# A change to a kernel

A Trainium2 kernel in Tile. Each change is traced through the code before it is run; then its result is given, and at the end why.

## The inputs

From the reference program:

~~~python
D_MODEL = 2048
BATCH = 1
SEQ = 256
DEPTH = 1
DIFF_WIDTH = D_MODEL // 2
SB_WIDTH = D_MODEL - DIFF_WIDTH
DIFF_QK_DIM = 64
DIFF_V_DIM = 2 * DIFF_QK_DIM
DIFF_HEADS = DIFF_WIDTH // DIFF_V_DIM
SB_HEAD_DIM = 128
SB_HEADS = SB_WIDTH // SB_HEAD_DIM
D_FF = 4 * D_MODEL
ROPE_THETA = 500000.0
ROPE_FRACTION_DEN = 4
BLOCK_Q = 128
NORM_EPS = 1e-6
NEG_INF = -1e30
PROJ_SPLITS = (
    2 * DIFF_HEADS * DIFF_QK_DIM,
    2 * DIFF_HEADS * DIFF_QK_DIM,
    DIFF_HEADS * DIFF_V_DIM,
    SB_HEADS * SB_HEAD_DIM,
    SB_HEADS * SB_HEAD_DIM,
    SB_HEADS * SB_HEAD_DIM,
)
PROJ_WIDTH = sum(PROJ_SPLITS)
kernel_name = "hymba_diff_stickbreaking_hybrid"
_first_inputs = setup_inputs
_narrow_inputs = setup_inputs
_drawn_inputs = setup_inputs
def setup_inputs(seed: int = 0) -> dict:
    key = jax.random.key(seed)
    ks = jax.random.split(key, 16)
    f32 = jnp.float32
    def normal(k, shape, scale):
        return jax.random.normal(k, shape, f32) * scale
    return {
        "x": normal(ks[0], (BATCH, SEQ, D_MODEL), 1.0),
        "ln1": 1.0 + normal(ks[1], (DEPTH, D_MODEL), 0.02),
        "w_in": normal(ks[2], (DEPTH, D_MODEL, PROJ_WIDTH), D_MODEL ** -0.5),
        "lambda_q1": normal(ks[3], (DEPTH, DIFF_QK_DIM), 0.1),
        "lambda_k1": normal(ks[4], (DEPTH, DIFF_QK_DIM), 0.1),
        "lambda_q2": normal(ks[5], (DEPTH, DIFF_QK_DIM), 0.1),
        "lambda_k2": normal(ks[6], (DEPTH, DIFF_QK_DIM), 0.1),
        "diff_head_norm": 1.0 + normal(ks[7], (DEPTH, DIFF_V_DIM), 0.02),
        "sb_head_norm": 1.0 + normal(ks[8], (DEPTH, SB_HEAD_DIM), 0.02),
        "w_out": normal(ks[9], (DEPTH, DIFF_WIDTH + SB_WIDTH, D_MODEL), (DIFF_WIDTH + SB_WIDTH) ** -0.5),
        "ln2": 1.0 + normal(ks[10], (DEPTH, D_MODEL), 0.02),
        "w_mlp_in": normal(ks[11], (DEPTH, D_MODEL, D_FF), D_MODEL ** -0.5),
        "w_mlp_out": normal(ks[12], (DEPTH, D_FF, D_MODEL), 0.2 * D_FF ** -0.5),
        "ln_f": 1.0 + normal(ks[13], (D_MODEL,), 0.02),
    }
def setup_inputs(seed=0):
    import zlib
    import numpy as np
    out = dict(_first_inputs(seed))
    spreads = {}
    factors = {'ln1': 2.785,
     'lambda_q1': 4.798,
     'lambda_k1': 3.482,
     'lambda_q2': 8.0,
     'diff_head_norm': 6.236,
     'sb_head_norm': 5.155,
     'ln2': 8.0,
     'ln_f': 2.775}
    for name, (base, spread) in spreads.items():
        noise = np.random.default_rng([zlib.crc32(name.encode()), seed]).standard_normal(out[name].shape)
        drawn = base * np.exp(spread * noise) if base else spread * noise
        out[name] = jnp.asarray(drawn.astype(out[name].dtype))
    for name, factor in factors.items():
        out[name] = (out[name] * factor).astype(out[name].dtype)
    return out
def setup_inputs(seed=0):
    out = dict(_narrow_inputs(seed))
    wider = {'lambda_q2': 12.0, 'diff_head_norm': 3.85, 'sb_head_norm': 3.8, 'ln_f': 3.12}
    for name, times in wider.items():
        mean = out[name].mean()
        out[name] = (mean + times * (out[name] - mean)).astype(out[name].dtype)
    return out
def setup_inputs(seed=0):
    import zlib
    import numpy as np
    out = dict(_drawn_inputs(seed))
    spreads = {}
    factors = {'lambda_q2': 6.33}
    for name, (base, spread) in spreads.items():
        noise = np.random.default_rng([zlib.crc32(name.encode()), seed]).standard_normal(out[name].shape)
        drawn = base * np.exp(spread * noise) if base else spread * noise
        out[name] = jnp.asarray(drawn.astype(out[name].dtype))
    for name, factor in factors.items():
        out[name] = (out[name] * factor).astype(out[name].dtype)
    return out
~~~

## The kernel

This version passes the check below.

~~~python
import math
from collections import deque
from contextlib import ExitStack
import concourse.bass as bass
import concourse.tile as tile
from concourse import mybir
from concourse.masks import make_identity
from concourse._compat import with_exitstack
F32 = mybir.dt.float32
F32R = mybir.dt.float32r
BF16 = mybir.dt.bfloat16
AF = mybir.ActivationFunctionType
ALU = mybir.AluOpType
AX = mybir.AxisListType
PSUM = bass.MemoryType.PSUM
P = 128
S = 256
D = 2048
DFF = 4 * D
NT = S // P
KT = D // P
NB = 512
CK = 4
HK = 2
HG = 4
EPS = 1e-6
TINY = 1e-36
NEG = -1e30
BIG = 2.0 ** 95
FMAX = 3.4028235e38
LN_IN = 2.0 ** -32
LN_OUT = -16.0 * math.log(2.0)
LAM_INIT = 0.8 - 0.6 * math.exp(-0.3 * 0)
W_BUFS = 3
S_BUFS = 4
START_ORDER = "x0 c0 x1 c1 m0 x2 c2 m1 c3 x3 m2 x4 c4 m3 c5 x5 m4 x6 c6 m5 c7 x7 m6"
WARM0, WARM1 = 5, 4
AHEAD = 3
@with_exitstack
def tile_hybrid_layer(
    ctx: ExitStack,
    tc: tile.TileContext,
    x: bass.AP,
    ln1: bass.AP,
    w_in: bass.AP,
    lambda_q1: bass.AP,
    lambda_k1: bass.AP,
    lambda_q2: bass.AP,
    lambda_k2: bass.AP,
    diff_head_norm: bass.AP,
    sb_head_norm: bass.AP,
    w_out: bass.AP,
    ln2: bass.AP,
    w_mlp_in: bass.AP,
    w_mlp_out: bass.AP,
    ln_f: bass.AP,
    rope: bass.AP,
    out: bass.AP,
):
    nc = tc.nc
    nc.scalar.preload_act_table_set("natural_log_exp_and_others")
    cpool = ctx.enter_context(tc.tile_pool(name="cpool", bufs=1))
    wpool = ctx.enter_context(tc.tile_pool(name="wpool", bufs=W_BUFS))
    spool = ctx.enter_context(tc.tile_pool(name="spool", bufs=S_BUFS))
    apool = ctx.enter_context(tc.tile_pool(name="apool", bufs=16))
    tiny = ctx.enter_context(tc.tile_pool(name="tiny", bufs=4))
    x_v = x[0].rearrange("(t p) c -> p t c", p=P)
    xt = [cpool.tile([P, NT, NB], F32, tag=f"x{nb}", name=f"x{nb}") for nb in range(4)]
    rows1 = cpool.tile([KT, P], F32, name="rows1")
    rows2 = cpool.tile([KT + 2, P], F32, name="rows2")
    lamv = cpool.tile([P, 4, 64], F32, name="lamv")
    rope_t = cpool.tile([P, NT, 2, 16], F32, name="rope_t")
    def small_loads():
        nc.sync.dma_start(rows2[0:KT, :], ln2[0].rearrange("(k p) -> k p", p=P))
        nc.sync.dma_start(rows2[KT:KT + 1, :], diff_head_norm)
        nc.sync.dma_start(rows2[KT + 1:KT + 2, :], sb_head_norm)
        nc.sync.dma_start(rope_t, rope)
        for i, l in enumerate((lambda_q1, lambda_k1, lambda_q2, lambda_k2)):
            nc.sync.dma_start(lamv[:, i, :], l[0].partition_broadcast(P))
    idle = cpool.tile([P, NB], BF16, name="idle")
    nc.vector.memset(idle, 0.0)
    ident = cpool.tile([P, P], F32, name="ident")
    make_identity(nc, ident)
    one_c = cpool.tile([P, 1], F32, name="one_c")
    nc.vector.memset(one_c, 1.0)
    eps_c = cpool.tile([P, 1], F32, name="eps_c")
    nc.vector.memset(eps_c, EPS * LN_IN)
    lnout_c = cpool.tile([P, 1], F32, name="lnout_c")
    nc.vector.memset(lnout_c, LN_OUT)
    three_c = cpool.tile([P, 1], F32, name="three_c")
    nc.vector.memset(three_c, 3.0)
    dmask = cpool.tile([P, 2 * P], F32, name="dmask")
    smask = cpool.tile([P, 2 * P], F32, name="smask")
    nc.gpsimd.memset(dmask, 0.0)
    nc.gpsimd.memset(smask, 0.0)
    for seg in (0, 1):
        for mask, base in ((dmask, 0), (smask, -1)):
            sl = mask[:, seg * P:(seg + 1) * P]
            nc.gpsimd.affine_select(out=sl, in_=sl, compare_op=ALU.is_ge, fill=NEG,
                                    base=base, pattern=[[-1, P]], channel_multiplier=1)
    def rsqrt_mean(ss, n, width, name, r, eps=EPS, most=FMAX):
        v = tiny.tile([P, n], F32, tag=f"v{n}", name=f"v_{name}")
        nc.vector.tensor_scalar(v, ss, 1.0 / width, eps, op0=ALU.mult, op1=ALU.add)
        nc.vector.tensor_scalar(v, v, TINY, BIG, op0=ALU.max, op1=ALU.min)
        lv = tiny.tile([P, n], F32, tag=f"lv{n}", name=f"lv_{name}")
        nc.scalar.activation(lv, v, AF.Ln, scale=LN_IN)
        r0 = tiny.tile([P, n], F32, tag=f"r0{n}", name=f"r0_{name}")
        nc.scalar.activation(r0, lv, AF.Exp, scale=-0.5, bias=lnout_c)
        a = tiny.tile([P, n], F32, tag=f"a{n}", name=f"a_{name}")
        nc.vector.scalar_tensor_tensor(a, v, -0.5, r0, op0=ALU.mult, op1=ALU.mult)
        nc.vector.tensor_tensor(a, a, r0, op=ALU.mult)
        nc.vector.scalar_tensor_tensor(a, a, 1.5, r0, op0=ALU.add, op1=ALU.mult)
        nc.vector.scalar_tensor_tensor(r, ss, most, a, op0=ALU.is_le, op1=ALU.mult)
    def split_pair(dst, ps, g, per_kt):
        if per_kt:
            for j in range(HK):
                nc.scalar.activation(dst[:, j, 0, :], ps[:, j * S:(j + 1) * S], AF.Copy, scale=g[:, j:j + 1])
            for j in range(HK):
                nc.vector.scalar_tensor_tensor(dst[:, j, 1, :], ps[:, j * S:(j + 1) * S], g[:, j:j + 1],
                                               dst[:, j, 0, :].bitcast(F32),
                                               op0=ALU.mult, op1=ALU.subtract)
        else:
            pv = ps.rearrange("p (k s) -> p k s", k=HK)
            nc.scalar.activation(dst[:, :, 0, :], pv, AF.Copy, scale=g)
            nc.vector.scalar_tensor_tensor(dst[:, :, 1, :], pv, g,
                                           dst[:, :, 0, :].bitcast(F32),
                                           op0=ALU.mult, op1=ALU.subtract)
    jobs = []
    chunks = []
    def add_chunk(view, products, after=None, pools=None):
        c = len(chunks)
        chunks.append(view)
        nh = CK // HK
        for h in range(nh):
            jobs.append((c, h, products, after if h == nh - 1 else None, pools))
    wt = {}
    sp = {}
    mlp = {"n": 0}
    state = {"dma": 0, "conv": 0, "job": 0, "ahead": AHEAD}
    def issue_dma():
        c = state["dma"]
        if c < len(chunks):
            pool = mlp["w"] if "w" in mlp and c % 2 else wpool
            t = pool.tile([P, CK, NB], F32, tag="w", name=f"w{c}")
            if c == 0:
                for h in range(2):
                    cs = slice(h * S, (h + 1) * S)
                    nc.sync.dma_start(xt[0][:, :, cs], x_v[:, :, cs])
                    if h == 0:
                        nc.sync.dma_start(rows1, ln1[0].rearrange("(k p) -> k p", p=P))
                    nc.sync.dma_start(t[:, h * HK:(h + 1) * HK, :], chunks[0][:, h * HK:(h + 1) * HK, :])
            else:
                if c < len(xt):
                    nc.sync.dma_start(xt[c], x_v[:, :, c * NB:(c + 1) * NB])
                step = HK if c == 1 else CK
                for k in range(0, CK, step):
                    ks = slice(k, k + step)
                    nc.sync.dma_start(t[:, ks, :], chunks[c][:, ks, :])
            if c == 3:
                small_loads()
            wt[c] = t
            state["dma"] += 1
    def issue_conv():
        i = state["conv"]
        if i >= len(jobs):
            return
        c, h, _, _, pools = jobs[i]
        state["conv"] += 1
        if c is None:
            return
        w = wt[c][:, h * HK:(h + 1) * HK, :]
        pool = mlp["split"] if "split" in mlp and i % 3 == 2 else spool
        ph, pl = pools or ((pool, "wh"), (pool, "wl"))
        wh = ph[0].tile([P, HK, NB], F32R, tag=ph[1], name=f"wh{i}")
        for j in (range(HK) if i == 0 else (slice(0, HK),)):
            state["wh"] = nc.scalar.copy(wh[:, j], w[:, j])
        wl = pl[0].tile([P, HK, NB], F32R, tag=pl[1], name=f"wl{i}")
        for j in (range(HK) if i == 0 else (slice(0, HK),)):
            state["wl"] = nc.vector.tensor_tensor(wl[:, j], w[:, j], wh[:, j].bitcast(F32), op=ALU.subtract)
        sp[i] = (wh, wl)
        if h == CK // HK - 1:
            del wt[c]
            issue_dma()
    side = deque()
    hooks = {}
    def tick(n=2):
        for task in list(side)[:n]:
            try:
                next(task)
            except StopIteration:
                side.remove(task)
    def run_jobs(upto, nside=3):
        while state["job"] < upto:
            i = state["job"]
            if i in hooks:
                hooks[i]()
            while state["conv"] < min(i + 1 + state["ahead"], len(jobs)):
                issue_conv()
            c, h, products, after, _ = jobs[i]
            products(h, *sp.pop(i, (None, None)))
            if after is not None:
                after()
            tick(nside)
            if n_proj <= i < n_out0:
                tick(nside)
            state["job"] += 1
    def products_acc(get_acc, act, k0, first, last):
        def f(h, wh, wl):
            acc = get_acc()
            for j in range(HK):
                kt = k0 + h * HK + j
                a = act(kt)
                for t in range(NT):
                    st = slice(t * P, (t + 1) * P)
                    s0 = first and h == 0 and j == 0
                    s1 = last and h == CK // HK - 1 and j == HK - 1
                    nc.tensor.matmul(acc[t], a[:, 0, st], wh[:, j, :], start=s0, stop=False)
                    nc.tensor.matmul(acc[t], a[:, 0, st], wl[:, j, :], start=False, stop=False)
                    state["mm"] = nc.tensor.matmul(acc[t], a[:, 1, st], wh[:, j, :], start=False, stop=s1)
        return f
    xs = [None] * (KT // HK)
    mixT = [None] * (KT // HK)
    def act_xs(kt):
        return xs[kt // HK][:, kt % HK]
    def act_mix(kt):
        while mixT[kt // HK] is None:
            tick()
        return mixT[kt // HK][:, kt % HK]
    ps_acc = ctx.enter_context(tc.tile_pool(name="ps_acc", bufs=4, space=PSUM))
    ps_tp = ctx.enter_context(tc.tile_pool(name="ps_tp", bufs=1, space=PSUM))
    attn = ExitStack()
    ap_ = attn.enter_context(tc.tile_pool(name="attn", bufs=2))
    ps_sc = attn.enter_context(tc.tile_pool(name="ps_sc", bufs=1, space=PSUM))
    ps_o = attn.enter_context(tc.tile_pool(name="ps_o", bufs=1, space=PSUM))
    def norm_columns(rows, n, name):
        gps = ps_sc.tile([P, n], F32, tag="sc", name=f"ps_{name}")
        nc.tensor.transpose(gps, rows, ident[:n, :n])
        g = cpool.tile([P, n], F32, name=name)
        nc.vector.tensor_copy(g, gps)
        return g
    gT = {}
    def keep_clock_up(n, name):
        warm = ps_acc.tile([P, NB], F32, tag="acc", name=f"warm_{name}")
        for _ in range(n):
            nc.tensor.matmul(warm, idle[:, :P], idle, start=True, stop=True)
    ghd = cpool.tile([P, 1], F32, name="ghd")
    lamc = cpool.tile([P, 2], F32, name="lamc")
    epsc = cpool.tile([P, 1], F32, name="epsc")
    mostc = cpool.tile([P, 1], F32, name="mostc")
    ss1 = cpool.tile([P, NT, 4], F32, name="ss1")
    rstd1 = cpool.tile([P, NT], F32, name="rstd1")
    rstd_dq = cpool.tile([P, NT], F32, name="rstd_dq")
    rstd_sq = cpool.tile([P, NT], F32, name="rstd_sq")
    def sumsq(dst, src, name):
        junk = cpool.tile([P, NB], F32, tag="junk", name=f"junk_{name}")
        nc.scalar.activation(junk, src, AF.Square, accum_out=dst)
    def x_pair(p2):
        if p2 == 0:
            gT[1] = norm_columns(rows1, KT, "g1T")
        pool, tag = ((ps_tp, "tp"), (ps_o, "o"))[p2 % 2]
        tp = pool.tile([P, HK * S], F32, tag=tag, name=f"xtp{p2}")
        for j in range(HK):
            kt = p2 * HK + j
            for t in range(NT):
                nc.tensor.transpose(tp[:, j * S + t * P:j * S + (t + 1) * P],
                                    xt[kt // 4][:, t, (kt % 4) * P:(kt % 4 + 1) * P], ident)
        if p2 == 0:
            keep_clock_up(WARM1, "b")
        xs[p2] = apool.tile([P, HK, 2, S], F32R, tag="act", name=f"xs{p2}")
        split_pair(xs[p2], tp, gT[1][:, p2 * HK:(p2 + 1) * HK], True)
    def x_norm():
        for nb in range(4):
            for t in range(NT):
                sumsq(ss1[:, t, nb:nb + 1], xt[nb][:, t, :], f"x{nb}{t}")
        ss1t = tiny.tile([P, NT], F32, tag="sst", name="ss1t")
        nc.vector.tensor_reduce(ss1t, ss1, axis=AX.X, op=ALU.add)
        rsqrt_mean(ss1t, NT, D, "rstd1", rstd1)
        nc.vector.tensor_scalar_mul(rstd_dq, rstd1, 64.0 ** -0.5)
        nc.vector.tensor_scalar_mul(rstd_sq, rstd1, 128.0 ** -0.5)
    def parameters():
        g = norm_columns(rows2, KT + 2, "g2T")
        gT[2] = g
        nc.vector.tensor_scalar_mul(ghd, g[:, KT:KT + 1], 1.0 - LAM_INIT)
        lamp = cpool.tile([P, 2, 64], F32, name="lamp")
        nc.vector.tensor_tensor(lamp, lamv[:, 0::2, :], lamv[:, 1::2, :], op=ALU.mult)
        lams = cpool.tile([P, 2], F32, name="lams")
        nc.vector.tensor_reduce(lams, lamp, axis=AX.X, op=ALU.add)
        lame = cpool.tile([P, 2], F32, name="lame")
        nc.scalar.activation(lame, lams, AF.Exp)
        neglam = cpool.tile([P, 1], F32, name="neglam")
        nc.vector.scalar_tensor_tensor(neglam, lame[:, 1:2], -LAM_INIT, lame[:, 0:1],
                                       op0=ALU.add, op1=ALU.subtract)
        size = cpool.tile([P, 1], F32, name="lamsize")
        nc.vector.scalar_tensor_tensor(size, neglam, -1.0, neglam, op0=ALU.mult, op1=ALU.max)
        nc.vector.tensor_scalar_max(size, size, 1.0)
        c = lamc[:, 0:1]
        nc.vector.reciprocal(c, size)
        nc.vector.tensor_tensor(lamc[:, 1:2], neglam, c, op=ALU.mult)
        nc.vector.scalar_tensor_tensor(epsc, c, EPS, c, op0=ALU.mult, op1=ALU.mult)
        nc.vector.scalar_tensor_tensor(mostc, c, FMAX, c, op0=ALU.mult, op1=ALU.mult)
    def x_norm_parameters():
        with ExitStack() as st:
            st.enter_context(tc.issue_after(state["wh"].ins))
            st.enter_context(tc.issue_after(state["wl"].ins))
            st.enter_context(tc.issue_after(state["mm"].ins))
            x_norm()
            parameters()
    hooks[KT // HK - 1] = x_norm_parameters
    def turn(dst, bl, src, engines):
        for t in range(NT):
            nc.vector.transpose(bl[:, t].rearrange("p f (k b) -> p f k b", b=32),
                                src[t].rearrange("p (k f a) -> p f k a", k=4, f=4))
        dv = dst.rearrange("p (t i) k b -> p t i (k b)", t=NT)
        for i in range(4):
            for f in range(4):
                engines[(i * 4 + f) % len(engines)].dma_start(
                    dv[f * 32:(f + 1) * 32, :, i, :], bl[i * 32:(i + 1) * 32, :, f, :])
    grp = {}
    def prep_task(kind):
        src = grp[kind, "src"]
        if kind[0] == "d":
            rotary(src, ap_.tile([P, 2, NT, 8, 16], F32, tag="bl", name=f"bl_{kind}", bufs=1))
        yield
        dst = ap_.tile([P, HG, S], F32, tag="qkT", name=f"T_{kind}", bufs=4)
        dv = dst.rearrange("p k (t i b) -> p t i k b", t=NT, i=4)
        sv = src.rearrange("p t (k f a) -> p t f k a", k=HG, f=4)
        for i in range(4):
            for f in range(4):
                nc.vector.transpose(dv[f * 32:(f + 1) * 32, :, i], sv[i * 32:(i + 1) * 32, :, f])
            yield
        grp[kind] = dst
    def rotary(src, scratch):
        v = src.rearrange("p t (g c) -> p t g c", c=64)
        cs = rope_t[:, :, 0:1, :]
        sn = rope_t[:, :, 1:2, :]
        ro, rs = scratch[:, 0], scratch[:, 1]
        for t in range(NT):
            nc.vector.tensor_tensor(ro[:, t, :, 0:8], v[:, t, :, 8:16],
                                    sn[:, t, :, 0:8].broadcast_to([P, 8, 8]), op=ALU.mult)
            nc.vector.tensor_tensor(ro[:, t, :, 8:16], v[:, t, :, 0:8],
                                    sn[:, t, :, 8:16].broadcast_to([P, 8, 8]), op=ALU.mult)
            nc.vector.tensor_tensor(rs[:, t], v[:, t, :, 0:16],
                                    cs[:, t].broadcast_to([P, 8, 16]), op=ALU.mult)
            nc.vector.tensor_tensor(v[:, t, :, 0:16], ro[:, t], rs[:, t], op=ALU.add)
    def finish_pair(o, g, kt2, name, **norm):
        ov = o.rearrange("p (g c) -> p g c", c=P)
        sq = ap_.tile([P, 4, P], F32, tag="sq", name=f"sq_{name}", bufs=1)
        nc.scalar.activation(sq, ov, AF.Square)
        ss = tiny.tile([P, 4], F32, tag="hss", name=f"hss_{name}")
        nc.vector.tensor_reduce(ss, sq, axis=AX.X, op=ALU.add)
        r = tiny.tile([P, 4], F32, tag="hr", name=f"hr_{name}")
        rsqrt_mean(ss, 4, P, name, r, **norm)
        on = ap_.tile([P, 4, P], F32, tag="on", name=f"on_{name}", bufs=1)
        nc.vector.tensor_tensor(on, ov, r.unsqueeze(2).broadcast_to([P, 4, P]), op=ALU.mult)
        yield
        tp = ps_tp.tile([P, 2 * S], F32, tag="tp", name=f"mtp_{name}")
        for i in range(4):
            nc.tensor.transpose(tp[:, i * P:(i + 1) * P], on[:, i, :], ident)
        yield
        mixT[kt2] = apool.tile([P, HK, 2, S], F32R, tag="act", name=f"mixT{kt2}")
        split_pair(mixT[kt2], tp, g, False)
    def diff_task(gi):
        while f"dk{gi}" not in grp:
            yield
        qT, kT = grp[f"dq{gi}"], grp[f"dk{gi}"]
        wTs = {}
        done = 0
        def values(h):
            v = grp[f"dv{gi}", "src"]
            nm, wT = wTs.pop(h)
            if h % 2 == 0:
                wTs["o"] = ps_o.tile([P, 512], F32, tag="o", name=f"o_{nm}")
            o = wTs["o"]
            pv_products(o, h, [wT[:, S:S + P]], [wT[:, 0:P], wT[:, P:S]], v)
            if h % 2 == 1:
                yield
                yield from finish_pair(o, ghd, (gi * HG + h) // 2, nm, eps=epsc, most=mostc)
        for h in range(HG):
            nm = f"d{gi}{h}"
            sc = ps_sc.tile([P, 2, 512], F32, tag="sc", name=f"sc_{nm}")
            for cs, qs, ks, last in ((slice(0, S), slice(P, S), slice(0, S), False),
                                     (slice(S, S + P), slice(0, P), slice(0, P), True)):
                for m in range(2):
                    dm = slice(m * 64, (m + 1) * 64)
                    nc.tensor.matmul(sc[:, m, cs], qT[dm, h, qs], kT[dm, h, ks],
                                     start=not last, stop=last, skip_group_check=True)
            yield
            nc.vector.tensor_tensor(sc[:, :, P:3 * P], sc[:, :, P:3 * P],
                                    dmask.unsqueeze(1).broadcast_to([P, 2, 2 * P]), op=ALU.add)
            nm4 = tiny.tile([P, 2, 2], F32, tag="nmax", name=f"nmax_{nm}")
            nc.vector.tensor_reduce(nm4[:, 1, :], sc[:, :, 0:S], axis=AX.X, op=ALU.max, negate=True)
            nc.vector.tensor_reduce(nm4[:, 0, :], sc[:, :, S:S + P], axis=AX.X, op=ALU.max, negate=True)
            e = ap_.tile([P, 2, 3 * P], F32, tag="e", name=f"e_{nm}", bufs=2)
            es = tiny.tile([P, 2, 2], F32, tag="es", name=f"es_{nm}")
            segs = {1: slice(0, S), 0: slice(S, S + P)}
            for qt in (1, 0):
                for m in range(2):
                    nc.scalar.activation(e[:, m, segs[qt]], sc[:, m, segs[qt]], AF.Exp,
                                         bias=nm4[:, qt, m:m + 1],
                                         accum_out=es[:, qt, m:m + 1])
            er = tiny.tile([P, 2, 2], F32, tag="er", name=f"er_{nm}")
            nc.vector.reciprocal(er, es)
            nc.vector.tensor_tensor(er, er, lamc.unsqueeze(1).broadcast_to([P, 2, 2]), op=ALU.mult)
            w = e[:, 0, :]
            for qt in (1, 0):
                s = segs[qt]
                nc.vector.tensor_scalar_mul(e[:, 1, s], e[:, 1, s], er[:, qt, 1:2])
                nc.vector.scalar_tensor_tensor(w[:, s], w[:, s], er[:, qt, 0:1], e[:, 1, s],
                                               op0=ALU.mult, op1=ALU.add)
            yield
            tp = ps_tp.tile([P, 2 * S], F32, tag="tp", name=f"wtp_{nm}")
            for i in range(3):
                nc.tensor.transpose(tp[:, i * P:(i + 1) * P], w[:, i * P:(i + 1) * P], ident)
            wT = ap_.tile([P, 3 * P], F32, tag="wT", name=f"wT_{nm}", bufs=4)
            nc.scalar.copy(wT, tp[:, :3 * P])
            wTs[h] = (nm, wT)
            yield
            if (f"dv{gi}", "src") in grp:
                yield from values(done)
                done += 1
        while (f"dv{gi}", "src") not in grp:
            yield
        while done < HG:
            yield from values(done)
            done += 1
    def pv_products(o, h, lhs0, lhs1, v):
        for qt, lhs in ((0, lhs0), (1, lhs1)):
            c0 = ((h % 2) * 2 + qt) * P
            for kb, l in enumerate(lhs):
                nc.tensor.matmul(o[:, c0:c0 + P], l, v[:, kb, h * P:(h + 1) * P],
                                 start=kb == 0, stop=kb == len(lhs) - 1)
    def sb_task(gi):
        while f"sk{gi}" not in grp:
            yield
        qT, kT = grp[f"sq{gi}"], grp[f"sk{gi}"]
        for hp in range(HG // 2):
            nm = f"s{gi}{hp}"
            sc = ps_sc.tile([P, 2, 512], F32, tag="sc", name=f"sc_{nm}")
            for hh in range(2):
                h = hp * 2 + hh
                nc.tensor.matmul(sc[:, hh, 0:S], qT[:, h, P:S], kT[:, h, 0:S],
                                 start=True, stop=False, skip_group_check=True)
                nc.tensor.matmul(sc[:, hh, S:S + P], qT[:, h, 0:P], kT[:, h, 0:P],
                                 start=False, stop=True, skip_group_check=True)
            yield
            nc.vector.tensor_tensor(sc[:, :, P:3 * P], sc[:, :, P:3 * P],
                                    smask.unsqueeze(1).broadcast_to([P, 2, 2 * P]), op=ALU.add)
            z = sc[:, :, :3 * P]
            t = ap_.tile([P, 2, 3 * P], F32, tag="e", name=f"t_{nm}", bufs=2)
            nc.scalar.activation(t, z, AF.Abs)
            nc.scalar.activation(t, t, AF.Exp, scale=-1.0)
            nc.scalar.activation(t, t, AF.Ln, bias=one_c)
            u = ap_.tile([P, 2, 3 * P], F32, tag="th", name=f"u_{nm}", bufs=1)
            nc.scalar.activation(u, z, AF.Relu)
            yield
            a = ap_.tile([P, 2, 3 * P], F32, tag="tl", name=f"a_{nm}", bufs=1)
            for hh in range(2):
                for s in (slice(0, S), slice(S, S + P)):
                    nc.vector.tensor_tensor_scan(a[:, hh, s][:, ::-1], u[:, hh, s][:, ::-1], t[:, hh, s][:, ::-1],
                                                 0.0, op0=ALU.add, op1=ALU.add)
            nc.vector.tensor_tensor(a, z, a, op=ALU.subtract)
            nc.scalar.activation(a, a, AF.Exp)
            yield
            while (f"sv{gi}", "src") not in grp:
                yield
            v = grp[f"sv{gi}", "src"]
            o = ps_o.tile([P, 512], F32, tag="o", name=f"o_{nm}")
            aT2 = ap_.tile([P, 2, 3 * P], F32, tag="th", name=f"aT_{nm}", bufs=1)
            for hh in range(2):
                tp = ps_tp.tile([P, 2 * S], F32, tag="tp", name=f"atp_{nm}{hh}")
                for i in range(3):
                    nc.tensor.transpose(tp[:, i * P:(i + 1) * P], a[:, hh, i * P:(i + 1) * P], ident)
                aT = aT2[:, hh, :]
                nc.scalar.copy(aT, tp[:, :3 * P])
                yield
                pv_products(o, hp * 2 + hh, [aT[:, S:S + P]], [aT[:, 0:P], aT[:, P:S]], v)
            yield
            yield from finish_pair(o, gT[2][:, KT + 1:KT + 2], KT // HK // 2 + (gi * HG + hp * 2) // 2, nm)
    cols = {"dq": 0, "dk": 1024, "dv": 2048, "sq": 3072, "sk": 4096, "sv": 5120}
    order = "dq0 dk0 dv0 sq0 sk0 sv0 dq1 dk1 sq1 sk1 sv1 dv1".split()
    def proj_block(kind):
        c0 = cols[kind[:2]] + int(kind[2]) * NB
        acc = {}
        def get_acc():
            if not acc:
                for t in range(NT):
                    acc[t] = ps_acc.tile([P, NB], F32, tag="acc", name=f"acc_{kind}{t}")
            return acc
        def after():
            isv = kind[1] == "v"
            dst = ap_.tile([P, NT, NB], F32, tag="v" if isv else "qk", name=f"src_{kind}",
                           bufs=2)
            sc_ = {"dq": rstd_dq, "sq": rstd_sq}.get(kind[:2], rstd1)
            for t in range(NT):
                nc.scalar.activation(dst[:, t, :], acc[t], AF.Copy, scale=sc_[:, t:t + 1])
            grp[kind, "src"] = dst
            if not isv:
                side.append(prep_task(kind))
            if kind[:2] == "dk":
                side.append(diff_task(int(kind[2])))
            if kind[:2] == "sk":
                side.append(sb_task(int(kind[2])))
        for c in range(KT // CK):
            view = w_in[0, c * CK * P:(c + 1) * CK * P, c0:c0 + NB].rearrange("(k p) n -> p k n", p=P)
            add_chunk(view, products_acc(get_acc, act_xs, c * CK, c == 0, c == KT // CK - 1),
                      after if c == KT // CK - 1 else None)
    for kind in order:
        proj_block(kind)
    n_proj = len(jobs)
    oacc = {}
    def get_oacc(nb):
        def f():
            if nb not in oacc:
                oacc[nb] = [ps_acc.tile([P, NB], F32, tag="acc", name=f"oacc{nb}{t}") for t in range(NT)]
            return oacc[nb]
        return f
    ss2 = cpool.tile([P, NT, 4], F32, name="ss2")
    xs2 = [None] * (KT // HK)
    def x2_task(nb):
        x2T = mlp["sb"].tile([P, NT * 4, 4, 32], F32, tag="hT", name=f"x2T{nb}", bufs=1)
        bl = mlp["sb"].tile([P, NT, 4, 4 * 32], F32, tag="bl", name=f"x2bl{nb}", bufs=1)
        turn(x2T, bl, [xt[nb][:, t, :] for t in range(NT)], [nc.sync, nc.gpsimd])
        yield
        yield
        for p2 in range(nb * 2, nb * 2 + 2):
            xs2[p2] = apool.tile([P, HK, 2, S], F32R, tag="act", name=f"xs2_{p2}")
            hi = [xs2[p2][:, j, 0, :].rearrange("p (i b) -> p i b", b=32) for j in range(HK)]
            lo = [xs2[p2][:, j, 1, :].rearrange("p (i b) -> p i b", b=32) for j in range(HK)]
            for j in range(HK):
                k, g = p2 % 2 * HK + j, gT[2][:, p2 * HK + j:p2 * HK + j + 1]
                nc.scalar.activation(hi[j], x2T[:, :, k, :], AF.Copy, scale=g)
            for j in range(HK):
                k, g = p2 % 2 * HK + j, gT[2][:, p2 * HK + j:p2 * HK + j + 1]
                nc.vector.scalar_tensor_tensor(lo[j], x2T[:, :, k, :], g, hi[j].bitcast(F32),
                                               op0=ALU.mult, op1=ALU.subtract)
            yield
    def oafter(nb):
        def f():
            for t in range(NT):
                nc.vector.tensor_tensor(xt[nb][:, t, :], xt[nb][:, t, :], oacc[nb][t], op=ALU.add)
            side.append(x2_task(nb))
            for t in range(NT):
                sumsq(ss2[:, t, nb:nb + 1], xt[nb][:, t, :], f"x2{nb}{t}")
        return f
    def out_chunk(nb, c, first, last):
        view = w_out[0, c * CK * P:(c + 1) * CK * P, nb * NB:(nb + 1) * NB].rearrange("(k p) n -> p k n", p=P)
        add_chunk(view, products_acc(get_oacc(nb), act_mix, c * CK, first, last),
                  oafter(nb) if last else None)
    ready = (0, 2, 3, 1)
    for c0, c1 in ((0, 2), (2, 3), (3, 4)):
        for nb in (0, 1):
            for i in range(c0, c1):
                out_chunk(nb, ready[i], i == 0, i == len(ready) - 1)
        if c1 == 3:
            n_out0 = len(jobs)
    for nb in (2, 3):
        for c in range(KT // CK):
            out_chunk(nb, c, c == 0, c == KT // CK - 1)
    n_out = len(jobs)
    def act_xs2(kt):
        while xs2[kt // HK] is None:
            tick()
        return xs2[kt // HK][:, kt % HK]
    def bank(name):
        i = mlp["n"] % 7
        mlp["n"] += 1
        pool = mlp["ps"] if i < 3 else ps_acc
        return pool.tile([P, NB], F32, tag="acc", name=name)
    FQ = 4
    FG = DFF // FQ // NB
    aT = {}
    ss3 = cpool.tile([P, NT, 5], F32, name="ss3")
    rs2 = {}
    def in_group(q, g):
        f0 = (q * FG + g) * NB
        acc = {}
        def get_acc():
            if not acc:
                for t in range(NT):
                    acc[t] = bank(f"ia{q}{g}{t}")
            return acc
        def turn_task():
            hT = mlp["sb"].tile([P, NT * 4, 4, 32], F32, tag="hT", name=f"hT{q}{g}", bufs=1)
            bl = mlp["sb"].tile([P, NT, 4, 4 * 32], F32, tag="bl", name=f"bl{q}{g}", bufs=1)
            turn(hT, bl, [acc[t] for t in range(NT)], [nc.sync, nc.gpsimd])
            yield
            nc.vector.scalar_tensor_tensor(hT, hT, 0.0, hT, op0=ALU.max, op1=ALU.mult)
            for kk in range(2):
                pair = apool.tile([P, HK, 2, S], F32R, tag="act", name=f"aT{q}{g}{kk}")
                s = hT[:, :, kk * 2:kk * 2 + 2, :].rearrange("p i k b -> p k i b")
                hi = pair[:, :, 0, :].rearrange("p k (i b) -> p k i b", b=32)
                lo = pair[:, :, 1, :].rearrange("p k (i b) -> p k i b", b=32)
                nc.scalar.copy(hi, s)
                nc.vector.tensor_tensor(lo, s, hi.bitcast(F32), op=ALU.subtract)
                aT[q, g * 2 + kk] = pair
                yield
        def after():
            side.append(turn_task())
            tick(1)
        for c in range(KT // CK):
            view = w_mlp_in[0, c * CK * P:(c + 1) * CK * P, f0:f0 + NB].rearrange("(k p) n -> p k n", p=P)
            add_chunk(view, products_acc(get_acc, act_xs2, c * CK, c == 0, c == KT // CK - 1),
                      after if c == KT // CK - 1 else None)
    def out_group(q, nb):
        acc = {}
        def get_acc():
            if not acc:
                for t in range(NT):
                    acc[t] = bank(f"ma{q}{nb}{t}")
            return acc
        def act(kt):
            while (q, kt // 2) not in aT:
                tick()
            return aT[q, kt // 2][:, kt % 2]
        def after():
            for t in range(NT):
                residual(nb, t, acc[t], slice(0, NB))
                if q == FQ - 1:
                    square_sum(nb, t, slice(0, NB), nb)
                    nc.vector.tensor_tensor(xt[nb][:, t, :], xt[nb][:, t, :],
                                            lnf_t[:, nb * NB:(nb + 1) * NB], op=ALU.mult)
        r0 = q * (DFF // FQ)
        views = [w_mlp_out[0, r0 + c * CK * P:r0 + (c + 1) * CK * P,
                           nb * NB:(nb + 1) * NB].rearrange("(k p) n -> p k n", p=P)
                 for c in range(KT // CK)]
        if (q, nb) != (FQ - 1, 3):
            for c in range(KT // CK):
                add_chunk(views[c], products_acc(get_acc, act, c * CK, c == 0, c == KT // CK - 1),
                          after if c == KT // CK - 1 else None)
            return
        kept = {}
        half = NB // 2
        def passes(o, t, cs, kt, w):
            a = act(kt)
            wh, wl = w
            st = slice(t * P, (t + 1) * P)
            j = kt % HK
            nc.tensor.matmul(o, a[:, 0, st], wh[:, j, cs], start=kt == 0, stop=False)
            nc.tensor.matmul(o, a[:, 0, st], wl[:, j, cs], start=False, stop=False)
            nc.tensor.matmul(o, a[:, 1, st], wh[:, j, cs], start=False, stop=kt == KT - 1)
        def first_token_tile(c):
            def f(h, wh, wl):
                kept[c * (CK // HK) + h] = (wh, wl)
                for j in range(HK):
                    passes(get_acc()[0], 0, slice(0, NB), c * CK + h * HK + j, (wh, wl))
            return f
        def first_done():
            residual(nb, 0, acc[0], slice(0, NB))
            base = square_base(0, nb)
            square_sum(nb, 0, slice(0, NB), nb)
            finish_tokens(0, base)
        def second_token_tile(hc):
            def f(h, wh, wl):
                o = acc[1] if hc == 0 else bank("ma_last")
                cs = slice(hc * half, (hc + 1) * half)
                for kt in range(KT):
                    passes(o[:, :half], 1, cs, kt, kept[kt // HK])
                residual(nb, 1, o[:, :half], cs)
                if hc == 1:
                    base = square_base(1, nb + 1)
                square_sum(nb, 1, cs, nb + hc)
                if hc == 1:
                    finish_tokens(1, base)
            return f
        act_tag = (apool, "act")
        for c in range(KT // CK):
            add_chunk(views[c], first_token_tile(c), first_done if c == KT // CK - 1 else None,
                      (act_tag, act_tag) if c < 2 else None)
        for hc in range(2):
            jobs.append((None, 0, second_token_tile(hc), None, None))
    def residual(nb, t, acc, cs):
        y = xt[nb][:, t, cs]
        nc.vector.scalar_tensor_tensor(y, acc, rs2["r"][:, t:t + 1], y, op0=ALU.mult, op1=ALU.add)
    def square_sum(nb, t, cs, i):
        y = xt[nb][:, t, cs]
        junk = cpool.tile([P, NB], F32, tag="junk", name=f"junk3{nb}{t}{i}")
        nc.scalar.activation(junk[:, cs], y, AF.Square, accum_out=ss3[:, t, i:i + 1])
    def square_base(t, n):
        b = tiny.tile([P, 1], F32, tag="sqb", name=f"sqb{t}")
        nc.vector.tensor_reduce(b, ss3[:, t, 0:n], axis=AX.X, op=ALU.add)
        return b
    def finish_tokens(t, base):
        last = ss3[:, t, 3 + t:4 + t]
        vm = tiny.tile([P, 1], F32, tag="fvm", name=f"fvm{t}")
        nc.vector.tensor_scalar(vm, last, base, BIG, op0=ALU.add, op1=ALU.min)
        lv = tiny.tile([P, 1], F32, tag="flv", name=f"flv{t}")
        nc.scalar.activation(lv, vm, AF.Ln, bias=eps_c, scale=LN_IN / D)
        r0 = tiny.tile([P, 1], F32, tag="fr0", name=f"fr0{t}")
        nc.scalar.activation(r0, lv, AF.Exp, scale=-0.5, bias=lnout_c)
        v = tiny.tile([P, 1], F32, tag="fv", name=f"fv{t}")
        nc.vector.tensor_scalar(v, vm, 1.0 / D, EPS, op0=ALU.mult, op1=ALU.add)
        ok = tiny.tile([P, 1], F32, tag="fok", name=f"fok{t}")
        nc.vector.tensor_scalar(ok, last, base, FMAX, op0=ALU.add, op1=ALU.is_le)
        nc.vector.tensor_scalar_mul(ok, ok, -0.5)
        a = tiny.tile([P, 1], F32, tag="fa", name=f"fa{t}")
        nc.vector.tensor_tensor(a, v, r0, op=ALU.mult)
        nc.vector.scalar_tensor_tensor(a, a, r0, three_c, op0=ALU.mult, op1=ALU.subtract)
        rf = cpool.tile([P, 1], F32, tag=f"rf{t}", name=f"rf{t}")
        nc.vector.scalar_tensor_tensor(rf, a, r0, ok, op0=ALU.mult, op1=ALU.mult)
        o_v = out[0, t * P:(t + 1) * P, :]
        h = NB // 2
        pieces = [(nc.vector, 0, 0, h), (nc.scalar, 1, 0, NB), (nc.vector, 0, h, NB), (nc.vector, 2, 0, NB),
                  (nc.vector, 3, 0, NB)]
        for eng, nb, c0, c1 in pieces:
            y = xt[nb][:, t, c0:c1]
            cs = slice(nb * NB + c0, nb * NB + c1)
            if nb == 3:
                nc.vector.scalar_tensor_tensor(y, y, rf, lnf_t[:, cs], op0=ALU.mult, op1=ALU.mult)
            elif eng is nc.scalar:
                nc.scalar.activation(y, y, AF.Copy, scale=rf)
            else:
                nc.vector.tensor_scalar_mul(y, y, rf)
            (nc.scalar if eng is nc.scalar else nc.sync).dma_start(o_v[:, cs], y)
    for q in range(FQ):
        for g in range(FG):
            in_group(q, g)
        for nb in range(4):
            out_group(q, nb)
    for _ in range(W_BUFS):
        issue_dma()
    with tc.manual_schedule(engines={mybir.EngineType.PE, mybir.EngineType.Activation, mybir.EngineType.DVE}):
        state["ahead"] = 0
        keep_clock_up(WARM0, "a")
        for step in START_ORDER.split():
            {"x": x_pair, "c": lambda i: issue_conv(), "m": lambda i: run_jobs(i + 1)}[step[0]](int(step[1]))
    state["ahead"] = AHEAD
    run_jobs(n_out0)
    while any(m is None for m in mixT):
        tick()
    attn.close()
    mlp["sb"] = ctx.enter_context(tc.tile_pool(name="mlp_sb", bufs=3))
    mlp["ps"] = ctx.enter_context(tc.tile_pool(name="mlp_ps", bufs=3, space=PSUM))
    lnf_t = mlp["sb"].tile([P, D], F32, tag="lnf", name="lnf_t", bufs=1)
    nc.sync.dma_start(lnf_t, ln_f.partition_broadcast(P))
    mlp["w"] = ctx.enter_context(tc.tile_pool(name="mlp_w", bufs=W_BUFS))
    gap = ctx.enter_context(tc.tile_pool(name="mlp_gap", bufs=1))
    gap.tile([P, 352], F32, name="mlp_gap")
    mlp["split"] = ctx.enter_context(tc.tile_pool(name="mlp_split", bufs=2))
    for _ in range(W_BUFS):
        issue_dma()
    state["ahead"] = AHEAD + 2
    run_jobs(n_out)
    ss2t = cpool.tile([P, NT], F32, name="ss2t")
    nc.vector.tensor_reduce(ss2t, ss2, axis=AX.X, op=ALU.add)
    rr2 = cpool.tile([P, NT], F32, name="rr2")
    nc.vector.tensor_scalar(rr2, ss2t, 1.0 / D, EPS, op0=ALU.mult, op1=ALU.add)
    nc.vector.reciprocal(rr2, rr2)
    rs2["r"] = rr2
    run_jobs(len(jobs))
def _rope_table():
    import numpy as np
    inv = np.float32(500000.0) ** (-np.arange(0, 16, 2, dtype=np.float32) / np.float32(16))
    ang = np.arange(S, dtype=np.float32)[:, None] * inv.astype(np.float32)[None, :]
    c, s = np.cos(ang.astype(np.float64)), np.sin(ang.astype(np.float64))
    t = np.stack([np.concatenate([c, c], 1), np.concatenate([-s, s], 1)], 1).astype(np.float32)
    return np.ascontiguousarray(t.reshape(NT, P, 2, 16).transpose(1, 0, 2, 3))
_INS = ['x', 'ln1', 'w_in', 'lambda_q1', 'lambda_k1', 'lambda_q2', 'lambda_k2', 'diff_head_norm',
        'sb_head_norm', 'w_out', 'ln2', 'w_mlp_in', 'w_mlp_out', 'ln_f']
_OUTS = [((1, 256, 2048), 'float32')]
def kernel(**inputs):
    import numpy as _np
    import concourse.bacc as _bacc
    import concourse.tile as _tile
    from concourse import mybir as _mybir
    from concourse.bass_utils import run_bass_kernel_spmd as _run
    nc = _bacc.Bacc("TRN2", target_bir_lowering=False, num_devices=1)
    arrays, args = {}, []
    tensors = [(name, inputs[name]) for name in _INS] + [("rope", _rope_table())]
    for name, a in tensors:
        a = _np.ascontiguousarray(a)
        arrays[f"in_{name}_dram"] = a
        args.append(nc.dram_tensor(f"in_{name}_dram", a.shape, _mybir.dt.from_np(a.dtype), kind="ExternalInput").ap())
    for i, (shape, dtype) in enumerate(_OUTS):
        dt = _mybir.dt.from_np(_np.dtype(dtype))
        args.append(nc.dram_tensor(f"out_{i}_dram", shape, dt, kind="ExternalOutput").ap())
    with _tile.TileContext(nc, schedule_with_timeline_sim=True) as tc:
        tile_hybrid_layer(tc, *args)
    r = _run(nc, [arrays], core_ids=[0])
    got = tuple(r.results[0][f"out_{i}_dram"] for i in range(len(_OUTS)))
    return got[0]
~~~

## The check

Each version is built for the chip and then run in the instruction-level simulator with its race detector on. The run must end, and the outputs must be finite and agree with the reference within bounds. A version can fail by a data race, a semaphore race, a deadlock, NaN or inf, wrong values, a read of memory that it has not written, or a refusal by the build. The simulator fills memory that was never written with NaN and refuses most reads of bytes that still belong to an earlier tile. Tile gives a tile its slot at its first write; tiles of one tag take their slots in the order in which the code first writes them, while other ready work may be reordered; a deadlock over slots is found when the kernel is built.

## Change 1, to the kernel above

~~~diff
--- before.py
+++ after.py
@@ -477,7 +477,7 @@
             yield
             yield from finish_pair(o, gT[2][:, KT + 1:KT + 2], KT // HK // 2 + (gi * HG + hp * 2) // 2, nm)
     cols = {"dq": 0, "dk": 1024, "dv": 2048, "sq": 3072, "sk": 4096, "sv": 5120}
-    order = "dq0 dk0 dv0 sq0 sk0 sv0 dq1 dk1 sq1 sk1 sv1 dv1".split()
+    order = "dq0 dk0 dv0 sq0 sk0 sv0 sq1 sk1 dq1 dk1 sv1 dv1".split()
     def proj_block(kind):
         c0 = cols[kind[:2]] + int(kind[2]) * NB
         acc = {}
~~~

### Trace

1. One hunk, one line: `order` moves `sq1 sk1` in front of `dq1 dk1`. It alters the order of blocks 6 to 9. Affected are the `w_in` column views, the tags `qk`, `qkT`, `acc`, `sc`, `tp`, `o`, `e`, `th`, `tl`, `sq`, `on`, `wT`, and the order of tasks in `side`. No shape or pool changes.

2. Columns and names. `c0 = cols[kind[:2]] + int(kind[2]) * NB` and `grp[kind]` are keyed by kind, so each block still reads its own columns. `mixT` indices come from `gi`, also unchanged. Values keep their meaning.

3. Tick arithmetic. A block has 4 chunks of 2 jobs, so block b ends at job 8b+7; `after()` precedes `tick(3)`. `prep_task` needs 6 steps. First trips: P_dq0 takes jobs 7 to 12; P_dk0 takes 15 to 20, and `diff_task(0)` starts at 20. With dv0 present at 23, it ends at 38. sk0 ends at 39, so `sb_task(0)` starts at 44, has sv0 at 47, and ends at 60.

4. Could sb1 now overlap sb0 on the single slots of `th` and `tl`? sk1 is block 7 and ends at 63; its prep finishes at 68, where sb1 starts. sb0 ended at 60. No overlap exists.

5. `qkT` with 4 slots: T_sq1 is first written at 56 and T_sk1 at 64, after diff0's last score products were issued. T_dq1 at 72 and T_dk1 at 80 follow sb0's end at 60. `v` with 2 slots: sv1 at 87 follows diff0's end, dv1 at 95 follows sb0's. These close.

6. Middle trips of sb1: 68 scores, 69 `t` and `u`, 70 `a`, then it waits for sv1. dk1 ends at 79, leaving `side` = [sb1, P_dk1, diff1]; all three fall within `tick(3)`. P_dk1 finishes at 84 and diff1 starts in that same tick.

7. diff1 by job: 84 sc0, 85 softmax, 86 wtp0, 87 sc1, 89 wtp1, 90 sc2, 92 wtp2, 93 sc3, 94 softmax, 95 wtp3 and yield. At 87, 90 and 93 dv1 does not exist, so no `values` call runs. Four `wT` tiles fit its 4 slots.

8. sb1 by job: 87 atp0 (sv1 ready), 88 first `pv_products` and atp1, 89 second pv, 90 `sq` and `on`, 91 mtp, 92 `mixT[6]` and next scores, 93 `t` and `u`, 94 `a`, 95 atp0 of hp=1. `side` is now [sb1, diff1].

9. Job 96 equals `n_proj`, so two ticks run. Its products use chunk `ready[0]` = 0, whose `mixT[0]` and `mixT[1]` exist, so `act_mix` adds none.
First tick: sb1 runs `pv_products`, first writing o_s11, and atp1. Then diff1 sees dv1, runs `values(0)`, which first writes o_d11 (name of head 0 of group 1: o_d10), and continues through `values(1)` to its yield.
Second tick: sb1 runs its second pv and yields. diff1 enters `finish_pair`: `nc.scalar.activation(sq, ov, AF.Square)` and the write of `on`.
Job 97, first tick: sb1 enters `finish_pair` and writes its own `sq` and `on`.

10. The label in step 9 is corrected: the diff accumulator is o_d10, the stickbreaking one o_s11. Code order in tag `o` (ps_o, bufs=1) is o_s11, then o_d10. In tags `sq` and `on` (bufs=1) it is diff's tile, then sb1's. Does any reordering resolve this crossing? Diff's `sq` reads o_d10, which cannot be written until o_s11 is released. o_s11's release needs its readers, sb1's `sq` and `on` instructions. sb1's `sq` must be first written after diff's `sq`, in tag order. The cycle is closed: o_d10 → o_s11 → sb1 `sq` → diff `sq` → o_d10.

11. Comparison with the earlier order: diff1 starts at 68 and stands first in `side`, having finished scores before dv1. At 95 it writes its `o`, at 96 its `sq`; sb1 writes its hp=1 `o` at 96 after that. Both tags then have diff first, so no crossing occurs there.

12. Weighing: indices, columns and early slot reuse hold. The crossed claims on `o` and `sq` arise from fixed Python trace order, not timing, and other ready work cannot break them. The forecast is a slot deadlock found while the kernel is built, before any value is computed.

Verdict before the run: it deadlocks (chance of passing: 4 in 100).

### Result

The version deadlocked.

~~~text
DeadlockException: Deadlock detected!
Tile o_d10_2725 (needed by I-2726, InstMatmult from kernel.py::430) is waiting for a slot of tag 'o' of pool 'ps_o' (bufs=1); all of that tag's slots are held by o_s11_2684.
Tile wh110_2995 (needed by I-2996, InstTensorCopy from kernel.py::176) is waiting for a slot of tag 'wh' of pool 'spool' (bufs=4); all of that tag's slots are held by wh105_2909, wh107_2943, wh108_2961, wh109_2977.
Tile w58_3032 (needed by I-3033, InstDMACopy from kernel.py::158) is waiting for a slot of tag 'w' of pool 'wpool' (bufs=3); all of that tag's slots are held by w55_2913, w56_2947, w57_2981.
If the tiles on a line above must be live at the same time, raise bufs= for their tag or give some of them another tag.
  line 776, in kernel: with _tile.TileContext(nc, schedule_with_timeline_sim=True) as tc:
~~~

## Trying a fix

Step 10 found this cycle: o_d10_2725 waits for the one `o` slot, held by o_s11_2684; the wh110 and w58 lines are likely its backlog. A repair can free stickbreaking's square and product from diff's `sq` and `on`; `tl` and `th`, spent by then, need no space.

~~~diff
--- before.py
+++ after.py
@@ -343,7 +343,7 @@
                                     cs[:, t].broadcast_to([P, 8, 16]), op=ALU.mult)
             nc.vector.tensor_tensor(v[:, t, :, 0:16], ro[:, t], rs[:, t], op=ALU.add)
-    def finish_pair(o, g, kt2, name, **norm):
+    def finish_pair(o, g, kt2, name, tags=("sq", "on"), **norm):
         ov = o.rearrange("p (g c) -> p g c", c=P)
-        sq = ap_.tile([P, 4, P], F32, tag="sq", name=f"sq_{name}", bufs=1)
+        sq = ap_.tile([P, 4, P], F32, tag=tags[0], name=f"sq_{name}", bufs=1)
         nc.scalar.activation(sq, ov, AF.Square)
         ss = tiny.tile([P, 4], F32, tag="hss", name=f"hss_{name}")
@@ -351,5 +351,5 @@
         r = tiny.tile([P, 4], F32, tag="hr", name=f"hr_{name}")
         rsqrt_mean(ss, 4, P, name, r, **norm)
-        on = ap_.tile([P, 4, P], F32, tag="on", name=f"on_{name}", bufs=1)
+        on = ap_.tile([P, 4, P], F32, tag=tags[1], name=f"on_{name}", bufs=1)
         nc.vector.tensor_tensor(on, ov, r.unsqueeze(2).broadcast_to([P, 4, P]), op=ALU.mult)
         yield
@@ -476,5 +476,6 @@
                 pv_products(o, hp * 2 + hh, [aT[:, S:S + P]], [aT[:, 0:P], aT[:, P:S]], v)
             yield
-            yield from finish_pair(o, gT[2][:, KT + 1:KT + 2], KT // HK // 2 + (gi * HG + hp * 2) // 2, nm)
+            yield from finish_pair(o, gT[2][:, KT + 1:KT + 2], KT // HK // 2 + (gi * HG + hp * 2) // 2, nm,
+                                   tags=("tl", "th"))
     cols = {"dq": 0, "dk": 1024, "dv": 2048, "sq": 3072, "sk": 4096, "sv": 5120}
     order = "dq0 dk0 dv0 sq0 sk0 sv0 sq1 sk1 dq1 dk1 sv1 dv1".split()
~~~

In `tl` the square follows `a`, whose transposes are traced earlier; in `th` the product follows `aT2`, read by both `pv_products` calls. Neither needs diff, so o_s11 is released and o_d10 follows. A 2 KiB tile fits each 3 KiB slot. One new wait, the next `u` behind `on`, ends with mtp, traced before it. In `tp` the order atp, diff's mtp, stickbreaking's mtp stays acyclic. A hidden later fault is the remaining risk, and a small one. Chance of passing: 90 in 100.

The patched version deadlocked.

~~~text
DeadlockException: Deadlock detected!
Tile o_d10_2725 (needed by I-2726, InstMatmult from kernel.py::430) is waiting for a slot of tag 'o' of pool 'ps_o' (bufs=1); all of that tag's slots are held by o_s11_2684.
Tile wh110_2995 (needed by I-2996, InstTensorCopy from kernel.py::176) is waiting for a slot of tag 'wh' of pool 'spool' (bufs=4); all of that tag's slots are held by wh105_2909, wh107_2943, wh108_2961, wh109_2977.
Tile w58_3032 (needed by I-3033, InstDMACopy from kernel.py::158) is waiting for a slot of tag 'w' of pool 'wpool' (bufs=3); all of that tag's slots are held by w55_2913, w56_2947, w57_2981.
If the tiles on a line above must be live at the same time, raise bufs= for their tag or give some of them another tag.
  line 777, in kernel: with _tile.TileContext(nc, schedule_with_timeline_sim=True) as tc:
~~~

### A second try, on top of the first

The same o_d10_2725 still waits for o_s11_2684, so the first patch fell short and its cause was incomplete. Both `finish_pair` calls still share tiny's `hss`, `hr` and the tags of `rsqrt_mean`. At job 96 the diff task traces its `hss`; stickbreaking's follows at 97. Tag order then holds stickbreaking's `hss` behind diff's, which needs o_d10; `on`, the last reader of o_s11, needs the `hr` computed from that `hss`. Four slots do not lift that order. wh105 and wh107 are held for jobs 105 and 107, which read `mixT[7]`, made from o_s11. A repair must trace all readers of o_s11 before o_d10. Dropping the yield after the second `pv_products` mends every shared tag at once, without more space; the moved blocks of `order` stay.

~~~diff
--- before.py
+++ after.py
@@ -475,5 +475,4 @@
                 yield
                 pv_products(o, hp * 2 + hh, [aT[:, S:S + P]], [aT[:, 0:P], aT[:, P:S]], v)
-            yield
             yield from finish_pair(o, gT[2][:, KT + 1:KT + 2], KT // HK // 2 + (gi * HG + hp * 2) // 2, nm,
                                    tags=("tl", "th"))
~~~

Stickbreaking's second pair moves one step earlier: scores 91, `a` 93, o_s11 written at 95, its second product, `hss` and `on` in the first tick of 96, ahead of o_d10. The risk is the shift elsewhere: `sc` runs d12, s11, d13, where d12's softmax needs nothing from s11; `tp` runs atp, wtp, stickbreaking's mtp, diff's mtp; `e` waits only on earlier transposes. No new cycle shows, and space is unchanged. Chance of passing: 88 in 100.

The patched version passed the check.

The run confirms that the crossing is gone for the check; the patched version was not run on a chip. The patch cures the fault and keeps the moved order, giving up one interleaving point in `sb_task`. The dropped yield was not tested without the `tl`/`th` tags; by the tick sequence the dropped yield alone also puts stickbreaking's `sq` and `on` ahead of diff's. "Must trace all readers" is false: separate `tiny` tags too could break the cycle. The second try's "`e` waits only on earlier transposes" is false as well: a `t` tile in that tag is freed by its scans, which need nothing from diff's accumulator. `values` takes one head and yields only after an odd head's products; where `dv` is there early, `diff_task` also yields between the two heads, so another block order could cross the tasks again.

## Why change 1 failed

Tiles of one tag are first written in code order, however many slots are free. A tag with four slots can therefore carry a crossing as a single-slot tag does, and the crossing on `sq` and `on` and the one on the tags of `tiny` were each enough to close the cycle with `o`. Before the change block order alone protected these lines: diff1 stood first in `side` and claimed the accumulator and the norm's tags before sb1's hp=1 did.

On a chip. The build stops while the instructions are being ordered, so no program exists and nothing reaches a chip.

The trace in hindsight. The forecast of a deadlock was right. Step 10 decided it, on the tick sequence of steps 8 and 9, and its cycle is real but not the only one: the first try took `sq` and `on` out of the crossing and the same message came back. The step overlooked the tags of `tiny`, which the two `finish_pair` calls also share; step 1's list of affected tags leaves them out too. Step 9's "first writes o_d11" is false: the tile is o_d10, as step 10 corrects and the message prints. Step 11's comparison holds: in the earlier order diff1 writes its `o` at 95 and its `sq` at 96, before those of sb1's hp=1. The patched version keeps the moved blocks and passes with stickbreaking first in both places.

To carry over. When a change reorders blocks that start interleaved generator tasks, list for each tag that the tasks share, whatever its number of slots, which task claims it first. If one task holds the slot that the other needs, the release of that slot needs a tile of a tag on which the other task leads, and that leading tile itself waits for the slot, the waits form a cycle.
